# A change to a kernel

A Trainium2 kernel in raw Bass. Each change is traced through the code before it is run; then its result is given, and at the end why.

## The inputs

From the reference program:

~~~python
D_MODEL = 1024
BATCH = 1
SEQ = 256
DEPTH = 2
MIX_WIDTH = D_MODEL
GMLP_WIDTH = MIX_WIDTH // 2
N_GMLP_HEADS = 8
GMLP_HEAD_DIM = GMLP_WIDTH // N_GMLP_HEADS
CHUNK = 128
DIFF_WIDTH = MIX_WIDTH - GMLP_WIDTH
N_DIFF_HEADS = 4
DIFF_V_DIM = DIFF_WIDTH // N_DIFF_HEADS
DIFF_HEAD_DIM = DIFF_V_DIM // 2
BLOCK_Q = 128
IN_WIDTH = 2 * GMLP_WIDTH + 3 * DIFF_WIDTH
D_FF = ((8 * D_MODEL // 3 + 127) // 128) * 128
N_EXPERTS = 8
TOP_K = 2
D_FF_EXPERT = D_FF
N_DENSE = (DEPTH + 1) // 2
N_MOE = DEPTH // 2
N_MOD = 6
EPS = 1e-6
kernel_name = "hybrid_gmlp_diffattn_moe_adaln"
_drawn_inputs = setup_inputs
def setup_inputs(seed: int = 0) -> dict:
    key = jax.random.key(seed)
    ks = jax.random.split(key, 32)
    f32 = jnp.float32
    nrm = lambda k, shape, s: jax.random.normal(k, shape, f32) * s
    D = D_MODEL
    return {
        "x": nrm(ks[0], (BATCH, SEQ, D), 1.0),
        "c": nrm(ks[1], (BATCH, D), 1.0),
        "w_ada": nrm(ks[2], (DEPTH, D, N_MOD * D), 0.5 * D ** -0.5),
        "b_ada": nrm(ks[3], (DEPTH, N_MOD * D), 0.02),
        "norm1_g": 1.0 + nrm(ks[4], (DEPTH, D), 0.02),
        "norm2_g": 1.0 + nrm(ks[5], (DEPTH, D), 0.02),
        "w_in": nrm(ks[6], (DEPTH, D, IN_WIDTH), D ** -0.5),
        "w_out": nrm(ks[7], (DEPTH, MIX_WIDTH, D), MIX_WIDTH ** -0.5),
        "gmlp_vnorm_g": 1.0 + nrm(ks[8], (DEPTH, GMLP_WIDTH), 0.02),
        "gmlp_ws": nrm(ks[9], (DEPTH, N_GMLP_HEADS, CHUNK, CHUNK), CHUNK ** -0.5),
        "gmlp_bs": 1.0 + nrm(ks[10], (DEPTH, N_GMLP_HEADS, CHUNK), 0.1),
        "lam_q1": nrm(ks[11], (DEPTH, DIFF_HEAD_DIM), 0.1),
        "lam_k1": nrm(ks[12], (DEPTH, DIFF_HEAD_DIM), 0.1),
        "lam_q2": nrm(ks[13], (DEPTH, DIFF_HEAD_DIM), 0.1),
        "lam_k2": nrm(ks[14], (DEPTH, DIFF_HEAD_DIM), 0.1),
        "diff_subln_g": 1.0 + nrm(ks[15], (DEPTH, DIFF_V_DIM), 0.02),
        "ffn_w_gate": nrm(ks[16], (N_DENSE, D, D_FF), D ** -0.5),
        "ffn_w_up": nrm(ks[17], (N_DENSE, D, D_FF), D ** -0.5),
        "ffn_w_down": nrm(ks[18], (N_DENSE, D_FF, D), D_FF ** -0.5),
        "w_router": nrm(ks[19], (N_MOE, D, N_EXPERTS), D ** -0.5),
        "moe_w_gate": nrm(ks[20], (N_MOE, N_EXPERTS, D, D_FF_EXPERT), D ** -0.5),
        "moe_w_up": nrm(ks[21], (N_MOE, N_EXPERTS, D, D_FF_EXPERT), D ** -0.5),
        "moe_w_down": nrm(ks[22], (N_MOE, N_EXPERTS, D_FF_EXPERT, D), D_FF_EXPERT ** -0.5),
        "final_g": 1.0 + nrm(ks[23], (D,), 0.02),
    }
def setup_inputs(seed=0):
    import zlib
    import numpy as np
    out = dict(_drawn_inputs(seed))
    spreads = {}
    factors = {'norm1_g': 7.039,
     'norm2_g': 3.762,
     'gmlp_vnorm_g': 8.0,
     'lam_q1': 4.446,
     'lam_k1': 4.929,
     'lam_q2': 6.103,
     'lam_k2': 5.383,
     'diff_subln_g': 25.076,
     'final_g': 8.525}
    for name, (base, spread) in spreads.items():
        noise = np.random.default_rng([zlib.crc32(name.encode()), seed]).standard_normal(out[name].shape)
        drawn = base * np.exp(spread * noise) if base else spread * noise
        out[name] = __import__('jax').numpy.asarray(drawn.astype(out[name].dtype))
    for name, factor in factors.items():
        out[name] = (out[name] * factor).astype(out[name].dtype)
    return out
~~~

## The kernel

This version passes the check below. Parts that the changes do not touch are left out, as marked.

~~~python
import math
from contextlib import ExitStack
import numpy as np
import concourse.bass as bass
from concourse import mybir
from concourse.alu_op_type import AluOpType as ALU
ACT = mybir.ActivationFunctionType
AX = mybir.AxisListType
F32 = mybir.dt.float32
F32R = mybir.dt.float32r
I32 = mybir.dt.int32
U32 = mybir.dt.uint32
# ... lines 13 to 26 left out
NE = 8
# ... lines 28 to 40 left out
ROUNDS_MAX = -(-SEQ // SLOTS)
# ... lines 42 to 103 left out
def trunk(nc, t, out):
# ... lines 105 to 127 left out
    with ctx:
# ... lines 129 to 238 left out
        before = sb("before", [P, P], offset=o + FB * 4)
# ... lines 240 to 524 left out
        def _(sp):
# ... lines 526 to 547 left out
            def load_expert(e, turn):
                for j, (kind, b, part) in enumerate(EXPERT):
# ... lines 550 to 552 left out
                    sp.wait_ge(split_done, turn * EXPERT_SPLITS + freed(ahead - RING, past))
# ... lines 554 to 558 left out
            with sp.Fori(0, NE) as e:
# ... lines 560 to 562 left out
            with sp.If(n_turns > NE):
                with sp.Fori(NE, n_turns) as turn:
                    load_expert(turn & (NE - 1), turn)
# ... lines 566 to 572 left out
        def _(pool):
# ... lines 574 to 648 left out
            def gather_tokens(turn):
                pool.wait_ge(idx_done, turn + 1)
# ... lines 651 to 654 left out
            def store_output(turn):
                pool.wait_ge(y_out, turn * 2 + 2)
                pool.wait_ge(row_now, turn + 1)
# ... lines 658 to 666 left out
            n_last = pool.value_load(rounds[0:1, 1:2], min_val=NE - 1, max_val=ROUNDS_MAX * NE - 1)
            with pool.Fori(0, n_last) as i:
# ... lines 669 to 673 left out
            store_output(n_last)
            pool.wait_ge(y_sent, n_last * 16 + 16)
# ... lines 676 to 680 left out
        def _(act):
# ... lines 682 to 1013 left out
            def expert_out(turn):
                act.wait_ge(y_free, turn + 1)
                act.wait_ge(split_used, turn * EXPERT_SPLITS + S_MOE)
# ... lines 1017 to 1041 left out
            n_last = act.value_load(rounds[0:1, 1:2], min_val=NE - 1, max_val=ROUNDS_MAX * NE - 1)
            def turn(i, last):
# ... lines 1044 to 1091 left out
            with act.Fori(0, n_last) as i:
                turn(i, False)
            turn(n_last, True)
            std_of_rows(2 * DEPTH, h_tok)
        @blk.vector
        def _(dve):
# ... lines 1098 to 1576 left out
            def make_idx(turn):
                dve.wait_ge(idx_mm, turn + 1)
                dve.tensor_copy(idx[0:SLOTS, 0:1], bank[7][0:SLOTS, 0:1]).then_inc(idx_done, 1)
                if not isinstance(turn, int):
                    dve.wait_ge(y_sent, turn * 16)
                    dve.wait_ge(row_next, turn)
                    dve.tensor_copy(idx[0:SLOTS, 2:3], idx[0:SLOTS, 1:2]).then_inc(row_now, 1)
                    dve.wait_ge(row_now, turn + 1)
# ... lines 1585 to 1622 left out
            n_last = dve.value_load(rounds[0:1, 1:2], min_val=NE - 1, max_val=ROUNDS_MAX * NE - 1)
            gathered_lo(0)
            first_lo(0, [1, 2])
            def turn(i, last):
                splits = i * EXPERT_SPLITS
                blocks = i * MBLK
                def gated(b):
                    w = M_WIDTH[b]
                    dve.wait_ge(m_sl, blocks + (b + 1))
                    dve.wait_ge(split_used, splits + (S_MOE + block_split(b, M_SPLITS[b] - 1) + 1))
                    dve.tensor_tensor(m_act[0:SLOTS, 0:w], m_silu[0:SLOTS, 0:w], up_bank(b), ALU.mult).then_inc(m_ac, 1)
                def hidden_lo(b):
                    end = b // (MBLK - 1)
                    cols = M_WIDTH[b] // P * SLOTS
                    dve.wait_ge(m_th, blocks + (b + 1))
                    dve.tensor_tensor((mT_lo, mT_lo_end)[end][:, :], bank[6][:, 0:cols],
                                      (mT_hi, mT_hi_end)[end][:, :].bitcast(F32), ALU.subtract).then_inc(m_tl, 1)
                def down_lo(b, c):
                    n, part = down_chunk(b, c)
                    split_lo(S_MOE + block_down(b, c), taken(n, part), down_raw(n, part), flat, splits)
                for b in range(MBLK):
                    for q in range(M_SPLITS[b]):
                        if b or q >= NB:
                            block_lo(i, b, q)
                        if b and q == GATED_AFTER[b]:
                            gated(b - 1)
                        if (b, q) == (0, 3) and not last:
                            make_pick(bass.ds(i + 1, 1))
                        if (b, q) == (1, 1) and last:
                            weighted_pick(i)
                        if (b, q) == (2, 0) and not last:
                            make_idx(i + 1)
                        if last and (b, q) in MIX_AFTER:
                            mix_quarter(MIX_AFTER.index((b, q)))
                    if b:
                        for c in range(MB // P):
                            down_lo(b - 1, c)
                            if c == HIDDEN_AFTER[b]:
                                hidden_lo(b - 1)
                down_lo(MBLK - 1, 0)
                gated(MBLK - 1)
                down_lo(MBLK - 1, 1)
                hidden_lo(MBLK - 1)
                if not last:
                    gathered_lo(i + 1)
                    first_lo(i + 1)
# ... lines 1669 to 1690 left out
            with dve.Fori(0, n_last) as i:
                turn(i, False)
            turn(n_last, True)
            dve.wait_ge(y_sent, n_last * 16 + 16)
            for half in range(2):
                if half == 0:
                    dve.wait_ge(y_left, 1)
                else:
                    dve.wait_ge(split_used, n_last * EXPERT_SPLITS + (EXPERT_SPLITS + S_MOE))
# ... lines 1700 to 1710 left out
        def _(pe):
# ... lines 1712 to 2042 left out
                                                    f_act[:, a, P * c:P * c + P], ident[:, :])
                        last.then_inc(fT_mm, 1)
                    for b in range(NBLK + 1):
                        for q in range(4):
                            if q == 3 and b and BESIDE_FFN[b - 1] and BESIDE_FFN[b - 1] not in SUM_AFTER_FFN:
                                ada_sum()
                            if b < NBLK and (b or q > 2):
                                for a in range(NT):
                                    if q == 0:
                                        pe.wait_ge(act_done, NT * (b - 1) + a + 1)
                                    last = gu_piece(b, q, a)
                                    if q == 3 and a == 0:
                                        last.then_inc(gu_mm, 1)
                                last.then_inc(split_used, 1)
                            if q == 1 and 0 < b < NBLK:
                                hidden_turned(b - 1)
                        if b:
                            pe.wait_ge(fT_lo_done, b)
                            def down_piece(c, a, half):
                                s = S_FFN + down_split(b - 1, c)
                                pe.wait_ge(split_done, taken(WHERE[("down", 0, b - 1, 0)], c))
                                cols = slice(CB * half, CB * half + CB)
                                return three(bank[2 * a + half][:, :],
                                             (fT_hi, fT_hi_end)[b // NBLK][:, a, P * c:P * c + P],
                                             (fT_lo, fT_lo_end)[b // NBLK][:, a, P * c:P * c + P],
                                             hi_of(s)[:, cols], lo_of(s)[:, cols],
                                             b == 1 and c == 0, b == NBLK and c == 1)
                            if b < NBLK:
                                for c in range(2):
                                    for a in range(NT):
                                        for half in range(2):
                                            last = down_piece(c, a, half)
                                    last.then_inc(split_used, 1)
                                    if b == NBLK - 1 and c == 0:
                                        hidden_turned(b)
                            else:
                                for a, half in BY_TILE[:3]:
                                    down_piece(0, a, half)
                                    down_piece(1, a, half).then_inc(down_end, 1)
                                down_piece(0, 1, 1).then_inc(split_used, 1)
                                down_piece(1, 1, 1).then_inc(split_used, 1)
            ada_sum()
            pe.wait_ge(route_in, 16)
            def router_turned(a, half):
                wait_rows(pe, (h_done, h_own), 3, a, half)
                for k in range(4):
                    last = pe.transpose(bank[2 * a + half][:, P * k:P * k + P],
                                        m_htok[:, a, P * (4 * half + k):P * (4 * half + k) + P], ident[:, :])
                last.then_inc(r_mm, 1)
            def router_logits(a, half):
                pe.wait_ge(r_out, 2 * a + half + 1)
                for k in range(4 * half, 4 * half + 4):
                    last = pe.matmul(bank[4][0:NE, P * a:P * a + P], w_route[:, k, :], r_hT[:, k, P * a:P * a + P],
                                     start=(k == 0), stop=(k == KT - 1))
                return last
            router_turned(0, 0)
            router_turned(0, 1)
            router_logits(0, 0)
            router_turned(1, 0)
            router_turned(1, 1)
            router_logits(0, 1)
            router_logits(1, 0)
            router_logits(1, 1).then_inc(logitT_mm, 1)
            pe.wait_ge(logitT_out, 1)
            for a in range(NT):
                last = pe.transpose(bank[5][:, NE * a:NE * a + NE], logitT[:, P * a:P * a + P], ident[0:NE, 0:NE])
            last.then_inc(logit_mm, 1)
            ada_sum()
            keep_warm(WARM_MASK, 6)
            pe.wait_ge(mask_done, 1)
            pe.matmul(bank[4][:, 32:32 + NE], before[:, :], mask[:, 0, :], start=True, stop=True)
            pe.matmul(bank[4][:, 40:40 + NE], ones_r[:, :].bitcast(F32), mask[:, 0, :], start=True, stop=False)
            pe.matmul(bank[4][:, 40:40 + NE], before[:, :], mask[:, 1, :], start=False, stop=True).then_inc(count_mm, 1)
            pe.matmul(bank[5][:, 64:64 + NE], ones_r[:, :].bitcast(F32), mask[:, 0, :], start=True, stop=False)
            pe.matmul(bank[5][:, 64:64 + NE], ones_r[:, :].bitcast(F32), mask[:, 1, :], start=False, stop=True).then_inc(total_mm, 1)
            keep_warm(WARM_PICK, 6)
            def token_numbers(turn):
                pe.wait_ge(pick_done, turn * 2 + 2)
                for a in range(NT):
                    last = pe.matmul(bank[7][0:SLOTS, 0:2], pick[:, a, :], rows_of[:, a, turn, :] if isinstance(turn, int) else rows_of[:, a, bass.ds(turn, 1), :].rearrange("p o c -> p (o c)"),
# ... lines 2123 to 2129 stand in the diff
                        last = pe.transpose(bank[2 + half][:, SLOTS * k:SLOTS * k + SLOTS],
                                            hg[0:SLOTS, P * (4 * half + k):P * (4 * half + k) + P],
                                            ident[0:SLOTS, 0:SLOTS])
                    last.then_inc(ga_mm, 1)
            pe.wait_ge(rows_lo_done, NT)
            pe.wait_ge(pick_done, 2)
            for half in range(2):
                cols = slice(CB * half, CB * half + CB)
                for a in range(NT):
                    pe.matmul(bank[2 + half][0:SLOTS, :], pick[:, a, :], rows_hi[:, a, cols], start=(a == 0), stop=False)
                    last = pe.matmul(bank[2 + half][0:SLOTS, :], pick[:, a, :], rows_lo[:, a, cols],
                                     start=False, stop=(a == NT - 1))
                last.then_inc(pick_mm, 1)
            pe.wait_ge(row_no_done, 1)
            pe.wait_ge(ada_out, len(ADA))
            token_numbers(0)
            keep_warm(WARM_WAIT, 6)
            pe.wait_ge(first_rows, 2)
            gathered(0)
            pe.wait_ge(rounds_done, 2)
            n_last = pe.value_load(rounds[0:1, 1:2], min_val=NE - 1, max_val=ROUNDS_MAX * NE - 1)
            def turn(i, final):
                splits = i * EXPERT_SPLITS
                blocks = i * MBLK
                def hidden_turned(b):
                    pe.wait_ge(m_ac, blocks + (b + 1))
                    for c in range(M_WIDTH[b] // P):
                        last = pe.transpose(bank[6][:, SLOTS * c:SLOTS * c + SLOTS], m_act[0:SLOTS, P * c:P * c + P],
                                            ident[0:SLOTS, 0:SLOTS])
                    last.then_inc(m_tm, 1)
                def block_products(b, q):
                    s = S_MOE + block_split(b, q)
                    products = []
                    for kk in range(2):
                        if b == MBLK - 1:
                            k = 2 * q + kk
                            dst = bank[2][0:SLOTS, :].rearrange("p (g n) -> p g n", g=2)
                            wh = hi_of(s).rearrange("p (g k n) -> p g k n", g=2, k=2)[:, :, kk, :]
                            wl = lo_of(s).rearrange("p (g k n) -> p g k n", g=2, k=2)[:, :, kk, :]
                        else:
                            k = 2 * (q % 4) + kk
                            dst = (gate_bank, up_bank)[q // 4](b)
                            wh = hi_of(s)[:, CB * kk:CB * kk + CB]
                            wl = lo_of(s)[:, CB * kk:CB * kk + CB]
                        products.append((dst, hgT_hi[:, k, :], hgT_lo[:, k, :], wh, wl, k == 0, k == KT - 1))
                    return products
                for b in range(MBLK + 1):
                    for q in range(M_SPLITS[b] if b < MBLK else 0):
                        kind, n, part = block_chunk(b, q)
                        pe.wait_ge(split_done, splits + taken(n, part))
                        products = block_products(b, q)
                        if b == 0 and q in (0, 2):
                            pe.wait_ge(ga_hi, i * 2 + (q // 2 + 1))
                            last = hi_then_lo(products, ga_lo, i * 2 + (q // 2 + 1))
                        else:
                            for product in products:
                                last = three(*product)
                        last.then_inc(split_used, 1)
                        if b and q == TRANSPOSES_AFTER[b]:
                            hidden_turned(b - 1)
                        if (b, q) == (1, 4) and not final:
                            token_numbers(i + 1)
                        if (b, q) == (2, 2) and final:
                            pe.wait_ge(last_pick, NT)
                            for a in range(NT):
                                last = pe.transpose(bank[7][0:SLOTS, P * a:P * a + P], pick_last[:, a, :], ident[:, :])
                            last.then_inc(put_mm, 1)
                    if b == 1:
                        pe.wait_ge(y_out, i * 2 + 2)
                    if b == MBLK and not final:
                        gathered(i + 1)
                    if b == MBLK and final:
                        pe.wait_ge(m_th, blocks + b)
                        for c in range(2):
                            n, part = down_chunk(b - 1, c)
                            pe.wait_ge(split_done, splits + taken(n, part))
                        for half in range(2):
                            products = []
                            for c in range(2):
                                s = S_MOE + block_down(b - 1, c)
                                cols = slice(CB * half, CB * half + CB)
                                products.append((bank[half][0:SLOTS, :], mT_hi_end[:, SLOTS * c:SLOTS * c + SLOTS],
                                                 mT_lo_end[:, SLOTS * c:SLOTS * c + SLOTS],
                                                 hi_of(s)[:, cols], lo_of(s)[:, cols], False, c == 1))
                            if half == 0:
                                hi_then_lo(products, m_tl, blocks + b).then_inc(y_left, 1)
                            else:
                                for product in products:
                                    last = three(*product)
                                    last.then_inc(split_used, 1)
                    elif b:
                        pe.wait_ge(m_th, blocks + b)
                        for c in range(M_WIDTH[b - 1] // P):
                            n, part = down_chunk(b - 1, c)
                            s = S_MOE + block_down(b - 1, c)
                            pe.wait_ge(split_done, splits + taken(n, part))
                            products = []
                            for half in range(2):
                                cols = slice(CB * half, CB * half + CB)
                                products.append((bank[half][0:SLOTS, :],
                                                 (mT_hi, mT_hi_end)[b // MBLK][:, SLOTS * c:SLOTS * c + SLOTS],
                                                 (mT_lo, mT_lo_end)[b // MBLK][:, SLOTS * c:SLOTS * c + SLOTS],
                                                 hi_of(s)[:, cols], lo_of(s)[:, cols],
                                                 b == 1 and c == 0, b == MBLK and c == 1))
                            if c == 0:
                                last = hi_then_lo(products, m_tl, blocks + b)
                            else:
                                for product in products:
                                    last = three(*product)
# ... lines 2239 to 2245 stand in the diff
            for a, half in BY_HALF:
                pe.wait_ge(y_gated, half + 1)
                pe.matmul(bank[2 + 2 * a + half][:, :], put[0:SLOTS, P * a:P * a + P],
                          y_sb[0:SLOTS, CB * half:CB * half + CB], start=True, stop=True).then_inc(back_mm, 1)
_IN = ["x", "c", "w_ada", "b_ada", "norm1_g", "norm2_g", "w_in", "w_out", "gmlp_vnorm_g", "gmlp_ws", "gmlp_bs",
       "lam_q1", "lam_k1", "lam_q2", "lam_k2", "diff_subln_g", "ffn_w_gate", "ffn_w_up", "ffn_w_down",
       "w_router", "moe_w_gate", "moe_w_up", "moe_w_down", "final_g"]
def kernel(**inputs):
    import concourse.bacc as bacc
    from concourse.bass_utils import run_bass_kernel_spmd
    nc = bacc.Bacc("TRN2", target_bir_lowering=False, num_devices=1)
    arrays, tensors = {}, {}
    for name in _IN:
        a = np.ascontiguousarray(inputs[name])
        arrays["in_" + name] = a
        tensors[name] = nc.dram_tensor("in_" + name, a.shape, mybir.dt.from_np(a.dtype), kind="ExternalInput").ap()
    out = nc.dram_tensor("out", (SEQ, D), F32, kind="ExternalOutput").ap()
    trunk(nc, tensors, out)
    r = run_bass_kernel_spmd(nc, [arrays], core_ids=[0])
    return np.asarray(r.results[0]["out"]).reshape(1, SEQ, D)
~~~

## The check

Each version is built for the chip and then run in the instruction-level simulator with its race detector on. The run must end, and the outputs must be finite and agree with the reference within bounds. A version can fail by a data race, a semaphore race, a deadlock, NaN or inf, wrong values, a read of memory that it has not written, or a refusal by the build. The simulator fills memory that was never written with NaN and refuses most reads of bytes that still belong to an earlier tile.

## Change 1, to the kernel above

~~~diff
--- before.py
+++ after.py
@@ -2123,7 +2123,7 @@
                                      start=(a == 0), stop=(a == NT - 1))
                 last.then_inc(idx_mm, 1)
             def gathered(turn):
-                if not isinstance(turn, int):
+                if not (isinstance(turn, int) and turn == 0):
                     pe.wait_ge(hg_in, turn * 16)
                 for half in range(2):
                     for k in range(4):
@@ -2239,7 +2239,9 @@
                             last.then_inc(split_used, 1)
                             if b == MBLK - 1 and c == 1:
                                 hidden_turned(b)
-            with pe.Fori(0, n_last) as i:
+            for i in range(NE - 1):
+                turn(i, False)
+            with pe.Fori(NE - 1, n_last) as i:
                 turn(i, False)
             turn(n_last, True)
             pe.wait_ge(put_done, 1)
~~~

### Trace

1. The hunks.
- Hunk 1, `gathered`: the guard on `pe.wait_ge(hg_in, turn * 16)` becomes `not (isinstance(turn, int) and turn == 0)`. It touches `hg_in`, `hg`, `bank[2]`, `bank[3]`.
- Hunk 2, TensorE turn loop: `pe.Fori(0, n_last)` becomes a Python loop over `range(NE - 1)` followed by `pe.Fori(NE - 1, n_last)`. Turns 0 to 6 now run with integer `i`. It touches every semaphore that `turn(i, False)` uses, and the helpers `token_numbers`, `gathered`, `hi_of`, `lo_of`, `three`, `hi_then_lo`.

2. Hunk 1 by hand. `gathered(0)` before the loop has integer 0, so it skips the wait as before. `gathered(i + 1)` at `b == MBLK and not final` is called with integers 1 to 7 in the unrolled turns. The old guard would have dropped the wait for these. The new guard emits `hg_in >= 16`, 32, ..., 112, the values the register form computed. In the loop, `i + 1` is an expression, `isinstance` is false, and the wait stays. The transposes of `hg` remain behind the gather.

3. The other `isinstance` on TensorE is in `token_numbers`. With integer `turn` 1 to 7 it reads `rows_of[:, a, turn, :]`, otherwise `rows_of[:, a, bass.ds(turn, 1), :]` flattened by `"p o c -> p (o c)"`. Both name the same row and give shape [P, c], with c = 2 to match `bank[7][0:SLOTS, 0:2]`. Is row 7 in bounds? `n_last >= NE - 1 = 7` by `min_val`, so the old loop always ran i = 6 and read row 7. The bytes read are unchanged. The wait `pick_done >= turn * 2 + 2` is unconditional: 4 for turn 1, 16 for turn 7. The lines that write `rows_of` are left out.

4. Semaphore targets in `turn`. With `splits = i * EXPERT_SPLITS` and `blocks = i * MBLK`, these waits are plain arithmetic that gives the same number for an integer or a register: `m_ac >= blocks + b + 1`, `split_done >= splits + taken(n, part)`, `ga_hi`/`ga_lo >= i * 2 + (q // 2 + 1)`, `y_out >= i * 2 + 2`, `m_th`, `m_tl`. For `ga_hi`: i = 0 gives 1 and 2, i = 3 gives 7 and 8, i = 6 gives 13 and 14. For `y_out`: 2, 8, 14. The increments (`split_used`, `m_tm`, `idx_mm`, `ga_mm`) sit on the same instructions, as many per turn as before. The consumers' counts on VectorE, ScalarE and GpSimd therefore still match.

5. Operand addresses. `hi_of(s)` and `lo_of(s)` take `s = S_MOE + block_split(b, q)` or `S_MOE + block_down(...)`, with no `i`. Banks, `hgT_hi`, `mT_hi` and `m_act` also carry no `i`. No tile, bank or operand type is new, so no SBUF or PSUM sum arises. The bodies of `three` and `hi_then_lo` are left out; `hi_then_lo` receives the wait value, now an integer in seven turns.

6. Trip counts. Old: i = 0 .. `n_last` − 1, then `turn(n_last, True)`. New: 0..6 static, then 7 .. `n_last` − 1, then the final turn. With `n_last = 15` the loop runs 7..14, eight trips, for 16 turns in total as before. With `n_last = 7`, which is one round of 8 experts, the loop is `pe.Fori(7, n_last)` with zero trips required.

7. Is a zero-trip `Fori` safe? Every loop of the passing code has at least one trip. `Fori(0, n_last)` has `n_last >= 7`. The one loop that can be empty is guarded: `with sp.If(n_turns > NE):` around `sp.Fori(NE, n_turns)`. The new loop has the same boundary (`n_last == 7` is `n_turns == 8`) and no such guard. The Trainium skill does not say whether this loop tests its bound before the first trip, and `Fori` is not printed. The SP guard suggests that an empty range needs protection, but does not prove it.

8. Follow the bottom-tested case with `n_last = 7`. TensorE would run `turn(7, False)`. Block 0 and the start of block 1 have their waits met, since the other engines run turn 7 as their last. At `(b, q) == (1, 4)`, `token_numbers(8)` waits `pick_done >= 18`. Inside its turns VectorE calls `make_pick` only `if ... not last`, for turns 1 to 7, so by the formula of step 3 the count stops at 16. TensorE would block, and the other engines would block on `split_used`: a deadlock. The case needs both a bottom-tested loop and a single round. The rounds depend on `SLOTS`, which is left out. The average load is 256 × 2 / 8 = 64 tokens per expert, and one round holds only if the busiest expert fits in `SLOTS`.

9. Neighbours and removals. No wait is removed. Matmuls keep program order across turn boundaries, and the cross-engine waits of the changed turns are those of steps 2 to 4. The instruction stream grows by seven bodies; the Trainium skill does not say that such a size is refused.

10. Weighing. Steps 2 to 5 close the race, value and bounds questions; the `hg` read is closed by `pe.wait_ge(hg_in, turn * 16)`. The one open fault is the unguarded loop at `n_last = 7`, which the printed SP code guards for exactly this boundary. A single round looks the likely case, as `min_val` is the designed common path. The forecast is a hang at `pick_done >= 18`; a pass follows if the loop tests first or two rounds occur.

Verdict before the run: it deadlocks (chance of passing: 47 in 100).

### Result

The version deadlocked.

~~~text
DeadlockException: Deadlock detected!
simulate(): machine quiescent with 7 timeline(s) still parked — deadlock:
  The program has branches, so an instruction said to be still to come may never run.
  Core 0: PE is stuck at I-12089 (FusedRegOps, just before kernel.py:2122): pick_done (Sem231) is 16 and must be >= 18. Everything found on this core that adds to it has run; DVE I-4026 (TensorScalarPtr, kernel.py:1575) is the last in program order.
  Core 0: DVE is stuck at I-4472 (TensorTensor, kernel.py:1105): hi_done (Sem111) is 583 and must be >= 584. ACT I-2347 (Activation, kernel.py:691) would add 1, but ACT is stuck at it; 46 more instructions would add to it.
  Core 0: ACT is stuck at I-2347 (Activation, kernel.py:691): split_used (Sem113) is 577 and must be >= 578. PE I-10645 (Matmult, kernel.py:1722) adds 1 on each pass of its loop, and PE is stuck in that loop at I-12089; 131 more instructions would add to it.
  Core 0: SP is stuck at I-528 (EventSemaphore, just before kernel.py:557): split_done (Sem112) is 679 and must be >= 680. DVE I-4472 (TensorTensor, kernel.py:1105) would add 1, but DVE is stuck at it; 46 more instructions would add to it.
  Core 0: PL is stuck at I-12009 (EventSemaphore, just after kernel.py:678): barrier_Pool_Activation_PE_DVE_SP_gather (Sem96) is 0 and must be >= 4. SP I-12006 (Drain, just after kernel.py:569) would add 1, but comes 183 instructions after I-528, where SP is stuck; 3 more instructions would add to it.
~~~

## Trying a fix

Step 8 already found this fault: PE stands at the wait in `token_numbers(8)`, `pick_done` 16 against 18, so `pe.Fori(NE - 1, n_last)` ran its body with `n_last` = 7. The repair must skip that loop when it is empty, as `sp.If(n_turns > NE)` does.

~~~diff
--- before.py
+++ after.py
@@ -2242,6 +2242,7 @@
             for i in range(NE - 1):
                 turn(i, False)
-            with pe.Fori(NE - 1, n_last) as i:
-                turn(i, False)
+            with pe.If(n_last > NE - 1):
+                with pe.Fori(NE - 1, n_last) as i:
+                    turn(i, False)
             turn(n_last, True)
             pe.wait_ge(put_done, 1)
~~~

With `n_last` = 7 the guard skips the loop, and PE goes from the seven unrolled turns to `turn(n_last, True)`, which is turn 7. With `n_last` = 15 the loop still makes eight trips. The counts match the other engines again. The new risks are whether `pe.If` accepts a comparison on this loaded value, and whether the race detector follows the waits across the branch. SP uses the same form, so a pass is likely. Chance of passing: 85 in 100.

The patched version passed the check.

The pass confirms that skipping `pe.Fori(NE - 1, n_last)` at `n_last` = 7 cures the hang and that `pe.If` accepts the comparison. The patch adds no ordering and keeps both hunks, though no run tested hunk 1 alone. The guarded body did not run in this check, so the forecast's eight trips at `n_last` = 15 are unproven, and the patched version was not run on a chip. The printed code shows no other place to mend.

## Why change 1 failed

The deciding rule is that this `Fori` runs its body once on an empty range. The rule follows from the two runs, since `Fori` is not printed. Before the change, TensorE's loop began at 0 with `min_val=NE - 1` on its end, so its range was never empty; SP's loop is protected by its `If`.

A program that takes the extra trip would hang on a chip too: the Trainium skill, "Debugging Trainium Hangs", lists unsatisfiable semaphore waits as a cause of hangs.

The trace in hindsight. Step 8 decided it. One clause there is false: "the other engines would block on `split_used`". In the message only ACT waits on it among them; DVE waits on `hi_done`, SP on `split_done` and Pool at the barrier.

Step 7 inferred the loop's behaviour from the SP guard, and step 10 guessed a single round, `SLOTS` being left out. The results settle both. Steps 3 and 5 rested on left-out lines (the writers of `rows_of`, the bodies of `three` and `hi_then_lo`); the patched version keeps the same unrolled turns, which clears them in the simulator for this input.

To carry over. When leading trips are peeled off a raw Bass `Fori` whose end is a loaded value, compare the new start with that value's `min_val`. If the start is not below it, the range can be empty: check that an `If` guards the loop, and count the waits that one extra trip would leave unmet.
